# A change to a kernel

A Trainium2 kernel in raw Bass. Each change is traced through the code before it is run; then its result is given, and at the end why.

## The inputs

From the reference program:

~~~python
D_MODEL = 1024
BATCH = 1
SEQ = 512
DEPTH = 1
GMLP_WIDTH = 512
GMLP_GROUPS = 8
GMLP_HEAD = GMLP_WIDTH // GMLP_GROUPS
CHUNK = 128
S5_WIDTH = 256
S5_GROUP_CH = 16
S5_GROUPS = S5_WIDTH // S5_GROUP_CH
S5_STATE = 64
P_TOTAL = 2 * GMLP_WIDTH + S5_WIDTH + 2 * D_MODEL
N_EXPERTS = 16
CAPACITY_FACTOR = 2
EXPERT_FF = 2048
EPS = 1e-6
D_MIX = D_MODEL
D_LRU = D_MIX // 2
LRU_HEADS = 8
LRU_HEAD_DIM = D_LRU // LRU_HEADS
LRU_CONV = 4
LRU_C = 8.0
D_RET = D_MIX - D_LRU
RET_HEADS = 4
RET_HEAD_DIM = D_RET // RET_HEADS
RET_CHUNK = 128
ROPE_BASE = 10000.0
D_IN = 2 * D_LRU + 4 * D_RET
SPLITS = (D_LRU, 2 * D_LRU, 2 * D_LRU + D_RET, 2 * D_LRU + 2 * D_RET, 2 * D_LRU + 3 * D_RET)
D_FF = 3 * D_MODEL
FFN_CONV = 3
NORM_EPS = 1e-6
_drawn_inputs = setup_inputs
def setup_inputs(seed=0):
    out = dict(first_inputs(seed))
    for name, value in second_inputs(seed + 1).items():
        if name != "x":
            out[name + "_2"] = value
    return out
def setup_inputs(seed=0):
    import zlib
    import numpy as np
    out = dict(_drawn_inputs(seed))
    spreads = {}
    factors = {'b_gate': 5.367,
     'gmlp_ln_g': 4.205,
     'gmlp_ln_b': 3.741,
     's5_lam_re': 64.0,
     's5_b_re': 2.79,
     's5_b_im': 2.812,
     's5_c_im': 2.756,
     's5_b_glu': 8.0,
     'norm2_g': 2.862,
     'lru_gate_a_b_2': 29.639,
     'lru_gate_x_b_2': 8.0,
     'ret_norm_gain_2': 3.051,
     'ffn_conv_b_2': 4.537,
     'lru_norm_gain_2': 2.677}
    for name, (base, spread) in spreads.items():
        noise = np.random.default_rng([zlib.crc32(name.encode()), seed]).standard_normal(out[name].shape)
        drawn = base * np.exp(spread * noise) if base else spread * noise
        out[name] = __import__('jax').numpy.asarray(drawn.astype(out[name].dtype))
    for name, factor in factors.items():
        out[name] = (out[name] * factor).astype(out[name].dtype)
    return out
~~~

## The kernel

This version passes the check below. Parts that the changes do not touch are left out, as marked.

~~~python
import math
from contextlib import ExitStack
import concourse.bass as bass
import concourse.mybir as mybir
import numpy as np
from concourse.alu_op_type import AluOpType as ALU
F32 = mybir.dt.float32
F32R = mybir.dt.float32r
U32 = mybir.dt.uint32
ACT = mybir.ActivationFunctionType
AX = mybir.AxisListType
P = 128
SEQ, D = 512, 1024
NT, KD = SEQ // P, D // P
EPS = 1e-6
# ... lines 16 to 21 left out
NJ = FF2 // 512
# ... lines 23 to 34 left out
P_BG, P_GLU, P_LRE, P_LIM, P_DT, P_SD = 48, 64, 66, 82, 98, 114
P_LCV, P_LGB, P_LAM, P_LG, P_RG, P_FF = 130, 150, 158, 162, 166, 170
P_GX = 362
# ... lines 38 to 57 left out
def decay_tables():
    log_g = np.log1p(-np.exp2(-5.0 - np.arange(RH)))
    diff = np.arange(SEQ)[None, :] - np.arange(P)[:, None]
    d = np.where(diff[:, None, :] >= 0, np.exp(np.maximum(diff, 0)[:, None, :] * log_g[None, :, None]), 0.0)
    return (d * HD ** -0.5).astype(np.float32)
def columns(v):
    return v.reshape(-1, P).T
def lay_out(i):
    small = np.zeros((P, NPRM), np.float32)
    gains = [i["norm1_g"], i["norm2_g"], i["final_g"], i["norm1_gain_2"], i["norm2_gain_2"], i["final_norm_gain_2"]]
    small[:, 0:P_BG] = np.concatenate([columns(g.reshape(-1)) for g in gains], 1)
    small[:, P_BG:P_BG + 16] = columns(i["b_gate"][0])
    small[:, P_GLU:P_GLU + 2] = columns(i["s5_b_glu"][0])
    for c, name in ((P_LRE, "s5_lam_re"), (P_LIM, "s5_lam_im")):
        small[:, c:c + SG] = i[name][0].transpose(0, 2, 1).reshape(P, SG)
    small[:, P_DT:P_DT + SG] = np.repeat(i["s5_log_dt"][0], SP_, axis=0)
    for j in range(4):
        small[32 * j:32 * j + SH, P_SD:P_SD + 4] = i["s5_d"][0][j::4].T
    lcv = np.concatenate([i["lru_conv_w_2"][0], i["lru_conv_b_2"]])
    small[:, P_LCV:P_LGB] = lcv.reshape(5, 4, P).transpose(2, 1, 0).reshape(P, 20)
# ... lines 78 to 80 left out
    fcv = np.concatenate([i["ffn_conv_w_2"][0], i["ffn_conv_b_2"]])
    small[:, P_FF:P_GX] = fcv.reshape(4, 2, NJ, 4, P).transpose(4, 2, 1, 3, 0).reshape(P, 32 * NJ)
    small[:, P_GX:NPRM] = i["norm2_g"][0].reshape(2, P, 4).transpose(1, 0, 2).reshape(P, KD)
    s5b = np.stack([i[n][0].transpose(0, 2, 1, 3).reshape(P, SG * SH) for n in ("s5_b_re", "s5_b_im")], 1)
    s5c = np.stack([i[n][0].transpose(0, 3, 1, 2).reshape(P, SG * SH) for n in ("s5_c_re", "s5_c_im")], 1)
    bs = i["gmlp_b_s"][0].reshape(4, 2, P)
    more = {
        "small": small, "s5b": s5b, "s5c": s5c,
        "x_t": i["x"][0].T.reshape(KD, P, SEQ).transpose(1, 0, 2),
        "w_s": i["w_in"][0][:, 1024:1024 + SW].reshape(KD, P, SW).transpose(1, 0, 2),
        "w_down_q": i["w_down"][0][NE - 1].reshape(4, P, 4, 4, 256).transpose(1, 3, 0, 2, 4).reshape(P, 4, XCH),
# ... lines 92 to 97 stand in the diff
class Chain:
    def __init__(self, eng, sem):
        self.eng, self.sem, self.n, self.base = eng, sem, 0, None
    def link(self, ins):
        self.n += 1
        ins.then_inc(self.sem, 1)
        self.eng.wait_ge(self.sem, self.n if self.base is None else self.base + self.n)
    def loop(self, i, n0, per):
        self.base, self.n = i * per, n0
    def after(self, n):
        self.base, self.n = None, n
def group(ap, n0, kt, nn=512):
    step = CH // nn
    return [(ap[k0 * P:min(k0 + step, kt) * P, n0:n0 + nn].rearrange("(k p) n -> p k n", p=P), min(step, kt - k0), nn)
            for k0 in range(0, kt, step)]
# ... lines 113 to 135 left out
def build(nc, w, out):
    ctx = ExitStack()
    with ctx:
        BASE = 16512
        def at(name, shape, dt, off):
            return nc.alloc_sbuf_tensor_at(name, shape, dt, offset=BASE + int(off * 1024))
        sems, chains = {}, {}
        def sem(name):
            if name not in sems:
                sems[name] = ctx.enter_context(nc.semaphore(name))
            return sems[name]
# ... lines 147 to 154 left out
        gains = prm[:, 0:P_BG].rearrange("p (n k) -> p n k", n=6)
        sm = at("sm", [P, 640], F32, 99)
        B = 102
        xt = at("xt", [P, KD, SEQ], F32, B + 89)
# ... lines 159 to 246 left out
        yyh = at("yyh", [P, D], F32R, B + 8)
        yyl = at("yyl", [P, D], F32R, B + 12)
# ... lines 249 to 256 left out
        rA = at("rA", [P, 4, SEQ], F32, B + 64)
        iA = at("iA", [P, 4, SEQ], F32, B + 72)
        dec = at("dec", [P, RH, SEQ], F32, B + 72)
        rot = at("rot", [P, 2, SEQ], F32, B + 80)
        bd = at("bd", [P, 2, 4, P], F32, B + 84)
        gr = at("gr", [P, 4, SEQ], F32, 72)
        ca = at("ca", [P, 4, SEQ], F32, B)
        cv = at("cv", [P, 4, SEQ], F32, B + 8)
# ... lines 265 to 272 stand in the diff
        gxx, gss, rtok = sm[:, 8:16], sm[:, 16:24], sm[:, 24:28]
        vmean = sm[:, 32:48]
        hot = sm[:, 150:198]
        pick = sm[:, 256:384]
        rs = [sm[:, 384 + 128 * j:512 + 128 * j] for j in range(2)]
        def lz(j):
            return sm[:, 200 + 4 * j:204 + 4 * j]
        ps = ctx.enter_context(nc.psum_tensor("ps", [P, 8, 512], F32))
        PP, QQ = 0, 4
        ident = cst[:, C_ID:C_ID + P]
        eps = sm[:, 0:1]
        ones = cst[:, C_ONE:C_ONE + P]
        first = weight_chunks(w)
        NFIRST = len(first)
        NEXP = NFIRST
        NX = 12 * NE
        second = second_chunks(w)
        NFFN = NEXP + len(second)
# ... lines 291 to 296 left out
        def expert_rows(m, i=None):
            e, j = divmod(m, 6)
            first = e if i is None else i * 2 + e
            if j < 4:
                return (wg, wu)[j // 2][bass.ds(first * D + 512 * (j % 2), 512), :].rearrange("(p k) n -> p k n", k=4)
# ... lines 302 to 312 left out
        def load_chunk(sp, n, i=None, chunk=None):
# ... lines 314 to 326 left out
        def make_hi(act, n, i=None, size=CH):
# ... lines 328 to 331 left out
            if used > 0:
                act.wait_ge(sem("pe_used"), num(used, i))
            act.activation(hi[slot][:, 0:size], raw[:, raw_slot(n), 0:size], ACT.Copy).then_inc(sem("hi_done"), 1)
        def make_lo(dve, n, i=None, size=CH):
# ... lines 336 to 339 left out
            if used > 0:
                dve.wait_ge(sem("pe_used"), num(used, i))
            dve.tensor_tensor(lo[slot][:, 0:size], raw[:, raw_slot(n), 0:size], hi[slot][:, 0:size].bitcast(F32),
                              ALU.subtract).then_inc(sem("lo_done"), 1)
        def dense(pe, bank, n0, ktiles, ah, al, token_major, nn=512, i=None, between=None):
            step = CH // nn
            n = n0
            for k0 in range(0, ktiles, step):
# ... lines 348 to 370 left out
                mm.then_inc(sem("pe_used"), 1)
                n += 1
        def chunk_mms(pe, n, bank, k0, nk, ah, al, token_major=False, opens=True, closes=True, by_tile=None, each=None,
                      after={}, lo_behind=False):
# ... lines 375 to 409 left out
            elif each:
                pe.wait_ge(sem("lo_done"), n + 1)
                for m in range(4):
# ... lines 413 to 415 left out
                    if m < 3:
                        mm.then_inc(sem(each), 1)
# ... lines 418 to 428 left out
            mm.then_inc(sem("pe_used"), 1)
        def squares(i):
            return (sq, rb) if i < 2 else (sq2, r4)
        def norm_squares(act, i, x, ready, tiles=range(KD)):
            for k in tiles:
                name, value = ready(k)
                act.wait_ge(sem(name), value)
                act.activation(squares(i)[0][:, k, :], x[:, k, :], ACT.Square).then_inc(sem("nrm_sq"), 1)
        NSQ, NTH = {0: 0, 1: KD, 4: 4 * KD, 5: 5 * KD}, {0: 1, 4: 3, 5: 4}
        def norm_sums(pe, i, bank, tiles=range(KD)):
            for k in tiles:
                pe.wait_ge(sem("nrm_sq"), NSQ[i] + k + 1)
                mm = pe.matmul(ps[:, bank, :], ones, squares(i)[0][:, k, :], start=(k == 0), stop=(k == KD - 1))
                if k == KD - 1:
                    mm.then_inc(sem("nrm_ps"), 1)
        def strip_sums(pe, i, bank):
            for k in range(KD):
                pe.wait_ge(sem("nrm_sq"), NSQ[i] + k + 1)
# ... lines 447 to 449 left out
            mm.then_inc(sem("nrm_ps"), 1)
        def strip(bank, t, c=0):
# ... lines 452 to 457 left out
        def strip_root(act, i, bank):
            act.wait_ge(sem("nrm_ps"), NTH[i])
            act.wait_ge(sem("set_done"), 1)
            act.activation(rs[0], ps[:, bank, 0:P], ACT.Sqrt, scale=1.0 / D, bias=eps).then_inc(sem("nrm_rms"), 1)
        def norm_root(act, i, bank):
            act.wait_ge(sem("nrm_ps"), NTH[i])
            act.wait_ge(sem("set_done"), 1)
            act.activation(squares(i)[1][:], ps[:, bank, :], ACT.Sqrt, scale=1.0 / D, bias=eps) \
                .then_inc(sem("nrm_rms"), 1)
# ... lines 467 to 484 left out
        def gather(pe, k, each=False):
# ... lines 486 to 505 left out
        def first_pe(pe):
# ... lines 507 to 542 left out
            mm.then_inc(sem("pe_used"), 1)
            pe.wait_ge(sem("cst_in"), 16)
            strip_sums(pe, 0, QQ + 3)
            def spread_first():
                pe.wait_ge(sem("rb_done"), 1)
                strip_spread(pe, rs[0], PP, SW)
                pe.transpose(ps[:, PP, SW + P:SW + 2 * P], rs[0], ident).then_inc(sem("rt_ps"), 1)
            chunk_mms(pe, 1, QQ, 0, 4, xh, xl, True, closes=False,
                      after={(0, 1): spread_first, (0, 2): lambda: pe.wait_ge(sem("nrm_rms"), 1)})
# ... lines 552 to 632 left out
        def first_act(act, a):
            act.wait_ge(sem("prm_in"), 16)
            a(TY[:, 2, :], prm[:, P_DT:P_DT + SG], ACT.Exp).then_inc(sem("exp_done"), 1)
            def x_hi(tiles):
                for k in tiles:
                    act.wait_ge(sem(f"x_in{min(k // 2, 2)}"), 16)
                    a(xh[:, k, :], xin[:, k, :], ACT.Copy, scale=gains[:, 0, k:k + 1]).then_inc(sem("xh_done"), 1)
            def half_hi(j, name):
                h = slice(j * CH // 2, (j + 1) * CH // 2)
                a(hi[0][:, h], raw[:, 0, h], ACT.Copy).then_inc(sem(name), 1)
# ... lines 643 to 646 left out
            a(TY[:, 9, :], TY[:, 3, :], ACT.Exp, scale=8.0).then_inc(sem("exp_done"), 1)
# ... lines 648 to 659 left out
            a(rtok, ps[:, PP, SW + P:SW + 2 * P:32], ACT.Copy).then_inc(sem("rt_done"), 1)
            a(rb[:].rearrange("p (t c) -> p t c", t=NT), ps[:, PP:PP + NT, SW:SW + P], ACT.Copy).then_inc(sem("spr_out"), 1)
            act.wait_ge(sem("rt_done"), 1)
            for t in range(NT):
                a(stok[:, t, :], ps[:, PP + t, 0:SW], ACT.Copy, scale=rtok[:, t:t + 1]).then_inc(sem("s_tok"), 1)
            make_hi(act, 3)
            act.wait_ge(sem("pe_used"), 3)
            for t in range(NT):
                a(vg[:, t, :], ps[:, QQ + t, :], ACT.Gelu, scale=rtok[:, t:t + 1]).then_inc(sem("qq_taken"), 1)
            def take_tables(q):
# ... lines 670 to 674 left out
                a(HS[:, q, :], ps[:, PP + 2 + q % 2, 0:15 * SH], ACT.Copy).then_inc(sem("hs_done"), 1)
# ... lines 676 to 678 left out
            a(sblkg[:].rearrange("b (g t h) -> b g t h", g=SG, t=BL),
              sblk[:].rearrange("b (t g h) -> b g t h", t=BL, g=SG), ACT.Copy).then_inc(sem("sblkg_done"), 1)
# ... lines 681 to 686 left out
            def gate(dst, half, second, name, first):
                for m in range(4):
                    act.wait_ge(sem("qq_taken"), first + m + 1)
                    c = P_BG + 8 * second + 4 * half + m
                    a(dst[:, m, :], dst[:, m, :], ACT.Sigmoid, bias=prm[:, c:c + 1]).then_inc(sem(name), 1)
# ... lines 692 to 695 left out
            a(sm[:, 128:132], sm[:, 141:149:2], ACT.Sqrt, bias=eps).then_inc(sem("exp_done"), 1)
# ... lines 697 to 701 left out
            for r in range(2):
                for j in range(2):
                    dps = ps[:, PP + 2 * r + j, :].rearrange("p (g b) -> p g b", b=NB)
                    a(DS[0:64, r, 8 * j:8 * j + 8, :], dps[0:64], ACT.Copy).then_inc(sem("ds_done"), 1)
                    a(DS[64:P, r, 8 * j:8 * j + 8, :], dps[64:P, :, ::-1], ACT.Copy).then_inc(sem("ds_done"), 1)
# ... lines 707 to 710 left out
            for r in range(2):
                a(Sn[0:64, r], DS[0:64, r], ACT.Copy).then_inc(sem("sn_done"), 1)
                a(Sn[64:P, r], DS[64:P, r, :, ::-1], ACT.Copy).then_inc(sem("sn_done"), 1)
# ... lines 714 to 722 left out
            for j, m in enumerate(ZQ):
                act.wait_ge(sem("uz_done"), j + 1)
                a(bah[:, m, :], uT[:, m, :], ACT.Copy).then_inc(sem("part_hi"), 1)
            make_hi(act, 13)
            act.wait_ge(sem("glu_ps"), 1)
            for m in range(2):
                a(sg[:, m, :], ps[:, PP + 2 + m, :], ACT.Sigmoid, bias=prm[:, P_GLU + m:P_GLU + m + 1]).then_inc(sem("sg_done"), 1)
            act.wait_ge(sem("y2_done"), 1)
            for m in range(2):
                a(bbh[:, m, :], sg[:, m, :], ACT.Copy).then_inc(sem("part_hi"), 1)
# ... lines 733 to 736 left out
            def merged(h):
                for m in range(4 * h, 4 * h + 4):
                    act.wait_ge(sem("mg_done"), m + 1)
                    a(xh[:, m, :], ga[h][:, m % 4, :], ACT.Copy).then_inc(sem("mh_hi"), 1)
# ... lines 741 to 745 left out
        def first_dve(dve, L):
            tt, ts, stt = dve.tensor_tensor, dve.tensor_scalar, dve.scalar_tensor_tensor
# ... lines 748 to 757 left out
            dve.memset(eps, EPS).then_inc(sem("set_done"), 1)
# ... lines 759 to 774 left out
            ts(y(7), y(7), -1.0, HALF_PI, ALU.mult, ALU.add).then_inc(sem("set_done"), 1)
# ... lines 776 to 815 left out
            for m in (1, 2, 4):
                if m == 4:
                    dve.wait_ge(sem("nrm_rms"), 1)
                    dve.reciprocal(rs[0], rs[0]).then_inc(sem("rb_done"), 1)
# ... lines 820 to 836 left out
            def outputs(q):
# ... lines 838 to 843 left out
                dve.sem_inc(sem("tab_q"), 1)
            def take(dst, n):
                dve.wait_ge(sem("spr_out"), 1)
                dve.wait_ge(sem("pe_used"), n)
# ... lines 848 to 947 left out
            def merge(h, branch, bank, n, name, gate):
                dve.wait_ge(sem("pe_used"), n)
# ... lines 950 to 976 left out
            dve.wait_ge(sem("pe_used"), 19)
            dve.wait_ge(sem("x2_in"), 16)
            for m in range(4):
                tt(xt[:, m, :], xt[:, m, :], ps[:, PP + m, :], ALU.add).then_inc(sem("x1_done"), 1)
            make_lo(dve, 20)
            for m in range(4):
                if m < 3:
                    dve.wait_ge(sem("x4_ps"), m + 1)
                else:
                    dve.wait_ge(sem("pe_used"), NFIRST)
                tt(xt[:, 4 + m, :], xt[:, 4 + m, :], ps[:, QQ + m, :], ALU.add).then_inc(sem("x1_done"), 1)
        LB, SB, HB, IB = 0, 1, (2, 3), 4
        def routing_pe(pe):
# ... lines 990 to 992 left out
            def turned(t, half):
                if half or t >= 2:
                    pe.wait_ge(sem("hth_done"), 4 * half + t - 1)
                for k in range(4):
                    mm = pe.transpose(ps[:, HB[t % 2], k * P:(k + 1) * P], xt[:, 4 * half + k, t * P:(t + 1) * P], ident)
                mm.then_inc(sem("hT_ps"), 1)
            def logits(k):
# ... lines 1000 to 1002 left out
                pe.wait_ge(sem("nrm_sq"), KD + k + 1)
# ... lines 1004 to 1007 left out
            def first_turned():
                pe.wait_ge(sem("x1_done"), 4)
                turned(0, 0)
                turned(1, 0)
# ... lines 1012 to 1019 left out
            chunk_mms(pe, 20, QQ, 4, 4, xh, xl, opens=False, each="x4_ps",
                      after={0: first_logits, 1: lambda: logits(4), 2: lambda: logits(5)})
# ... lines 1022 to 1068 left out
        def experts_pe(pe):
# ... lines 1070 to 1072 left out
            pe.sem_inc(sem("sc_ps"), KD)
            def pair(i, first=False, last=False):
                for u in range(2):
# ... lines 1076 to 1090 left out
                    def down(c):
                        n = 12 * u + 8 + c
                        half = c // 2
# ... lines 1094 to 1172 left out
        def experts_act(act, a):
            def take_turned(t, half):
                act.wait_ge(sem("hT_ps"), 4 * half + t + 1)
                a(htk[:, t, 512 * half:512 * half + 512].rearrange("p (k m) -> p k m", k=4),
                  ps[:, HB[t % 2], :].rearrange("p (m k) -> p k m", k=4), ACT.Copy).then_inc(sem("hth_done"), 1)
            def square(k):
                act.wait_ge(sem("x1_done"), k + 1)
                a(sqx[:, k, :], xt[:, k, :], ACT.Square).then_inc(sem("nrm_sq"), 1)
# ... lines 1181 to 1188 left out
            a(rtk, ps[:, LB, NE:P:32], ACT.Sqrt, scale=1.0 / D, bias=eps).then_inc(sem("rt_done"), 1)
# ... lines 1190 to 1193 left out
            def take_xe(q, turn):
                act.wait_ge(sem("gx_ps"), turn)
                for k in (2 * q, 2 * q + 1):
                    last = a(xe[:, k, :], ps[:, TB + q % 2, (k % 2) * P:(k % 2 + 1) * P], ACT.Copy,
                             scale=prm[:, P_GX + k:P_GX + k + 1])
# ... lines 1199 to 1201 left out
            def pair(i, last=False, first=False):
                for u in range(2):
# ... lines 1204 to 1213 left out
                    if u == 1 and last:
                        for q in range(4):
                            act.wait_ge(sem("xs_used"), NX - 3 + q)
                            for nn in range(2):
                                o = 64 * nn
                                a(yy[64:P, 256 * q + 128 * nn:256 * q + 128 * nn + 128], ps[o:o + 64, last_bank(q), 0:P], ACT.Copy,
                                  scale=cur[o:o + 64, 1, 1:2]).then_inc(sem("yy_done"), 1)
                            act.wait_ge(sem("yy_done"), YLAST + 2 * (q + 1))
                            a(yyh[:, 256 * q:256 * q + 256], yy[:, 256 * q:256 * q + 256], ACT.Copy).then_inc(sem("part_hi"), 1)
# ... lines 1223 to 1228 left out
                    for h in range(2):
                        o = 64 * h
                        a(yy[64 * u:64 * u + 64, 512 * h:512 * h + 512], ps[o:o + 64, YB, :], ACT.Copy,
                          scale=cur[o:o + 64, u, 1:2]).then_inc(sem("yy_done"), 1)
# ... lines 1233 to 1236 left out
        def experts_dve(dve, L):
            tt, ts = dve.tensor_tensor, dve.tensor_scalar
            dve.sem_inc(sem("sc_taken"), KD + 1)
            for name in ("yy_done", "t1_done"):
                dve.sem_inc(sem(name), 1)
# ... lines 1242 to 1288 left out
            def take_scattered(m, turn):
                dve.wait_ge(sem("sc_ps"), turn)
                tt(xt[:, m, :], xt[:, m, :], ps[:, TB + m % 3, :], ALU.add).then_inc(sem("sc_taken"), 1)
# ... lines 1292 to 1337 left out
            stt = dve.scalar_tensor_tensor
# ... lines 1339 to 1342 left out
            def add_last(m):
                dve.wait_ge(sem("sc_ps"), KD * (NE // 2) + m + 1)
                tt(xt[:, m, :], xt[:, m, :], ps[:, scatter_bank(m), :], ALU.add).then_inc(sem("sc_taken"), 1)
# ... lines 1346 to 1372 left out
        def new_tile(act, m):
            act.wait_ge(sem("sc_taken"), SCS - KD + m + 1)
            act.activation(xh[:, m, :], xt[:, m, :], ACT.Copy, scale=gxx[:, m:m + 1]).then_inc(sem("xh_done"), 1)
            act.activation(sqs[:, m, :], xt[:, m, :], ACT.Square).then_inc(sem("nrm_sq"), 2)
        def second_pe(pe):
            chunk_mms(pe, N2, PP, 0, 4, xh, xl, closes=False, by_tile=("xl_done", KD + 1), lo_behind=True,
                      after={(0, 0): lambda: last_scatter(pe, 3)})
            pe.wait_ge(sem("sc_taken"), SCS - 1)
            pe.wait_ge(sem("gss_done"), 1)
            for k in range(KD):
                pe.wait_ge(sem("nrm_sq"), 2 * KD + 2 * k + 2)
                for t in range(NT):
                    mm = pe.matmul(strip(YB, t), wrg[:, k, :], sqs[:, k, t * P:(t + 1) * P], start=(k == 0), stop=(k == KD - 1))
            mm.then_inc(sem("nrm_ps"), 1)
            def spread_two():
# ... lines 1388 to 1392 left out
                pe.transpose(ps[:, QQ + 1, 0:P], rs[0], ident).then_inc(sem("rt_ps"), 1)
# ... lines 1394 to 1451 left out
            def spread_lru():
                pe.wait_ge(sem("rb_done"), 2)
# ... lines 1454 to 1465 left out
            chunk_mms(pe, N2 + 9, PP, 4, 4, xh, xl, opens=False,
                      after={(0, 0): first_scores, (0, 2): second_scores, (1, 1): second_values})
            pe.wait_ge(sem("o_done"), 2)
            chunk_mms(pe, N2 + 10, QQ, 0, 4, xh, xl, closes=False,
                      after={(0, 1): third_scores, (0, 3): fourth_scores, (1, 3): lru_sum})
            chunk_mms(pe, N2 + 11, QQ, 4, 4, xh, xl, opens=False,
                      after={(0, 0): head_vars, (0, 1): spread_lru, (0, 3): spread_heads})
# ... lines 1473 to 1475 left out
            chunk_mms(pe, N2 + 13, QQ, 0, 4, mh, ml, closes=False)
            pe.wait_ge(sem("mix_lo"), KD)
            chunk_mms(pe, N2 + 14, PP, 4, 4, xh, xl, opens=False)
            chunk_mms(pe, N2 + 15, QQ, 4, 4, xh, xl, opens=False)
            pe.wait_ge(sem("x3_done"), 4)
            chunk_mms(pe, NFFN, PP, 0, 4, xh, xl, closes=False, by_tile=("xl_done", 2 * KD + 1))
            pe.wait_ge(sem("x3_done"), KD)
            strip_sums(pe, 4, QQ + 3)
            def spread_fourth():
                pe.wait_ge(sem("rb_done"), 3)
                strip_spread(pe, rs[0], QQ, P).then_inc(sem("rt_ps"), 1)
            chunk_mms(pe, NFFN + 1, PP, 4, 4, xh, xl, opens=False, by_tile=("xl_done", 2 * KD + 5), after={1: spread_fourth})
            pe.wait_ge(sem("spr_out"), 3)
            for h in range(2):
                chunk_mms(pe, NFFN + 2 + h, QQ, 4 * h, 4, xh, xl, opens=(h == 0), closes=(h == 1))
            def part(n, i, j):
                pe.wait_ge(sem("fy_done"), lin(j, i, 2, -1))
                pe.wait_ge(sem("dn_taken"), lin(j, i, 2, -1))
                dense(pe, PP, n, KD, xh, xl, False, i=i)
                pe.wait_ge(sem("fy_done"), lin(j, i, 2, 0))
                pe.wait_ge(sem("dn_taken"), lin(j, i, 2, 0))
                dense(pe, QQ, n + 2, KD, xh, xl, False, i=i)
            def way_down(n, i, j, jd, opens=True, closes=True):
                pe.wait_ge(sem("act_lo"), lin(j, i, 1, jd - j[0] + 1))
                pe.wait_ge(sem("fy_done"), lin(j, i, 2, 1))
                dense(pe, PP, n, 4, aH[jd % 2], aL[jd % 2], False, i=i)
                pe.wait_ge(sem("fy_done"), lin(j, i, 2, 2))
                dense(pe, QQ, n + 1, 4, aH[jd % 2], aL[jd % 2], False, i=i)
            with pe.Fori(0, NJ // 2 - 1) as i:
                for u in range(2):
                    part(NFFN + 4 + 6 * u, (i, 12), (1 + u, 2))
# ... lines 1507 to 1547 stand in the diff
        def score(h, J):
            b = (4, 0)[h // 2]
            return (ps[:, b, :], ps[:, b + 1, 0:384], ps[:, b + 2, 0:256], ps[:, b + 1, 384:512])[J]
        def weights(h, J):
            o = (0, 512, 896, 1152, 1280)
            return sw[h % 2][:, o[J]:o[J + 1]]
        def second_act(act, a):
            for m in range(4, KD):
# ... lines 1556 to 1560 left out
            a(lz(1), lz(0), ACT.Exp, scale=-1.0).then_inc(sem("lam_step"), 1)
            act.wait_ge(sem("lam_step"), 3)
            a(lz(3), lz(2), ACT.Ln).then_inc(sem("lam_step"), 1)
            act.wait_ge(sem("nrm_ps"), 2)
            a(rs[0], ps[:, YB, 0:P], ACT.Sqrt, scale=1.0 / D, bias=sm[:, 2:3]).then_inc(sem("nrm_rms"), 1)
            make_hi(act, N2 + 3)
            act.wait_ge(sem("rt_ps"), 2)
            for j, dst in ((1, r12), (0, r1)):
                a(dst[:].rearrange("p (t c) -> p t c", t=NT), ps[:, QQ:QQ + 4, 256 + P * j:256 + P * (j + 1)], ACT.Copy) \
                    .then_inc(sem("rms_step"), 1)
            a(rtok, ps[:, QQ + 1, 1:P:32], ACT.Copy).then_inc(sem("rt_done"), 1)
            make_hi(act, N2 + 4)
            act.wait_ge(sem("conv_step"), 1)
            for m in range(4):
                c = P_LCV + 5 * m
                last = a(xc[:, m, :], lx[:, m, :], ACT.Identity, scale=prm[:, c + 3:c + 4], bias=prm[:, c + 4:c + 5])
            last.then_inc(sem("conv_step"), 1)
            act.wait_ge(sem("rt_done"), 3)
            act.wait_ge(sem("pe_used"), N2 + 4)
            for t in range(NT):
                a(v2[:, t, :], ps[:, QQ + t, :], ACT.Copy, scale=rtok[:, t:t + 1]).then_inc(sem("v2_done"), 1)
# ... lines 1582 to 1599 left out
            a(rA[:], rA[:], ACT.Sqrt).then_inc(sem("lru_step"), 1)
            def swap(bank):
                for o, f in ((0, 64), (64, 0)):
                    a(qs[o:o + 64], ps[f:f + 64, bank:bank + 4, :], ACT.Copy).then_inc(sem("swap_done"), 1)
            make_hi(act, N2 + 7)
            act.wait_ge(sem("pe_used"), N2 + 6)
# ... lines 1606 to 1608 left out
            act.wait_ge(sem("pe_used"), N2 + 8)
# ... lines 1610 to 1612 left out
            def take_o(h):
                act.wait_ge(sem("av_ps"), h + 1)
                a(qr[:, h, :], ps[:, VB[h], :], ACT.Copy).then_inc(sem("o_done"), 1)
# ... lines 1616 to 1622 left out
            for m in range(4):
                a(xc[:, m, :], rA[:, m, :], ACT.Square).then_inc(sem("lsq_done"), 1)
            make_hi(act, N2 + 12)
            take_o(3)
            for h in range(RH):
                act.wait_ge(sem("o_done"), h + 1)
                a(kr[:, h, :], qr[:, h, :], ACT.Square).then_inc(sem("csq_done"), 1)
            act.wait_ge(sem("lsum_ps"), 1)
            a(rs[0], ps[:, 0, 0:P], ACT.Sqrt, scale=1.0 / LW, bias=eps).then_inc(sem("lrms_done"), 1)
            act.wait_ge(sem("hvar_ps"), 1)
            a(rs[1], ps[:, 1, P:2 * P], ACT.Sqrt, scale=1.0 / HD, bias=eps).then_inc(sem("hstd_done"), 1)
            act.wait_ge(sem("rt_ps"), 3)
            a(rl[:].rearrange("p (t c) -> p t c", t=NT), ps[:, 0:NT, 2 * P:3 * P], ACT.Copy).then_inc(sem("spr_out"), 1)
            for m in range(4):
                act.wait_ge(sem("mix_done"), m + 1)
                a(mh[:, m, :], rA[:, m, :], ACT.Copy).then_inc(sem("mix_hi"), 1)
# ... lines 1639 to 1642 left out
            for h in range(RH):
                act.wait_ge(sem("mix_done"), 5 + h)
                a(xh[:, 4 + h, :], qr[:, h, :], ACT.Copy).then_inc(sem("mix_hi"), 1)
# ... lines 1646 to 1648 left out
            def new_tiles(tiles):
                for m in tiles:
                    act.wait_ge(sem("x3_done"), m + 1)
                    a(xh[:, m, :], xt[:, m, :], ACT.Copy, scale=gains[:, 4, m:m + 1]).then_inc(sem("xh_done"), 1)
                    a(sq2[:, m, :], xt[:, m, :], ACT.Square).then_inc(sem("nrm_sq"), 1)
            act.wait_ge(sem("pe_used"), N2 + 15)
            new_tiles(range(4))
            make_hi(act, NFFN + 1)
            act.wait_ge(sem("pe_used"), N2 + 16)
# ... lines 1658 to 1660 left out
            a(r4[:].rearrange("p (t c) -> p t c", t=NT), ps[:, QQ:QQ + NT, P:2 * P], ACT.Copy).then_inc(sem("spr_out"), 1)
            def part(n, i, j, down=True):
# ... lines 1663 to 1665 left out
                for b in range(2):
# ... lines 1667 to 1669 left out
                    for m in range(4):
                        last = a((ca, cv)[b][:, m, :], fy[b][:, m, :], ACT.Identity,
                                 scale=fp[:, p, b, m, 2:3], bias=fp[:, p, b, m, 3:4])
# ... lines 1673 to 1678 left out
                if down:
                    make_hi(act, n + 6, i)
                act.wait_ge(sem("prod_done"), lin(j, i, 1, 1))
                a(aH[p][:], ca[:], ACT.Copy).then_inc(sem("act_hi"), 1)
                if down:
                    make_hi(act, n + 7, i)
            part(NFFN, None, (0, 0), down=False)
            with act.Fori(0, NJ // 2 - 1) as i:
# ... lines 1687 to 1703 stand in the diff
            dve.memset(bd[:], 0.0).then_inc(sem("bd_zero"), 1)
            lam = prm[:, P_LAM:P_LAM + 4]
            ts(lz(6), lam, -1.0, 0.0, ALU.mult, ALU.max)
            stt(lz(0), lam, -1.0, lam, ALU.mult, ALU.max).then_inc(sem("lam_step"), 1)
            make_lo(dve, N2 + 2)
            dve.wait_ge(sem("lam_step"), 2)
            ts(lz(2), lz(1), 1.0, None, ALU.add).then_inc(sem("lam_step"), 1)
            dve.wait_ge(sem("lam_step"), 3)
            L(ts(lz(7), lz(2), 1.0, None, ALU.subtract))
            L(ts(lz(8), lz(7), 0.0, None, ALU.is_equal))
# ... lines 1714 to 1716 left out
            L(dve.reciprocal(lz(7), lz(7)))
# ... lines 1718 to 1720 left out
            ts(lz(4), lz(9), 8.0, None, ALU.mult)
            ts(lz(5), lz(9), -8.0, None, ALU.mult).then_inc(sem("lam_step"), 1)
            dve.wait_ge(sem("nrm_rms"), 2)
            dve.reciprocal(rs[0], rs[0]).then_inc(sem("rms_step"), 1)
# ... lines 1725 to 1728 left out
            dve.wait_ge(sem("pe_used"), N2 + 2)
            tt(lx[:], ps[:, PP:PP + 4, :], by_token(r12, 4), ALU.mult).then_inc(sem("conv_step"), 1)
            dve.wait_ge(sem("tab_in"), 16)
# ... lines 1732 to 1759 left out
            stt(rA[:], xc[:], 1.0, rA[:], ALU.add, ALU.mult).then_inc(sem("lru_step"), 1)
# ... lines 1761 to 1776 left out
            dve.wait_ge(sem("pe_used"), N2 + 6)
# ... lines 1778 to 1781 left out
            dve.wait_ge(sem("pe_used"), N2 + 8)
# ... lines 1783 to 1787 left out
            def decay(h):
                dve.wait_ge(sem("tab_in"), 32)
# ... lines 1790 to 1798 left out
            dve.wait_ge(sem("pe_used"), N2 + 10)
# ... lines 1800 to 1808 left out
            dve.reciprocal(rs[0], rs[0]).then_inc(sem("rb_done"), 1)
            dve.wait_ge(sem("hstd_done"), 1)
            dve.reciprocal(rs[1], rs[1]).then_inc(sem("rv_done"), 1)
# ... lines 1812 to 1823 left out
            dve.wait_ge(sem("pe_used"), N2 + 12)
# ... lines 1825 to 1839 left out
            def add(bank, half, name, every):
                for m in range(4):
                    last = tt(xt[:, 4 * half + m, :], xt[:, 4 * half + m, :], ps[:, bank + m, :], ALU.add)
                    if every:
                        last.then_inc(sem(name), 1)
                if not every:
                    last.then_inc(sem(name), 1)
# ... lines 1847 to 1852 left out
            dve.wait_ge(sem("pe_used"), N2 + 15)
# ... lines 1854 to 1856 left out
            dve.wait_ge(sem("pe_used"), N2 + 16)
            add(QQ, 1, "x3_done", True)
            new_rest(range(4, KD))
            dve.wait_ge(sem("nrm_rms"), 3)
            dve.reciprocal(rs[0], rs[0]).then_inc(sem("rb_done"), 1)
            for h in range(2):
                dve.sem_inc(sem("dn_taken"), 1)
            def part(n, i, j, down=True, adds=True):
# ... lines 1865 to 1868 left out
                for b in range(2):
                    dst = (ca, cv)[b]
                    dve.wait_ge(sem("spr_out"), 3)
                    dve.wait_ge(sem("pe_used"), num(n, i, 1, 2 + 2 * b))
# ... lines 1873 to 1876 left out
                    for tap in range(1, 3):
                        if tap == 2:
                            dve.wait_ge(sem("ftap_one"), lin(j, i, 2, b + 1))
                        for m in range(4):
                            last = stt(dst[:, m, tap:], fy[b][:, m, 0:SEQ - tap], fp[:, p, b, m, 2 - tap:3 - tap],
# ... lines 1882 to 1887 left out
                if down and adds:
                    dve.wait_ge(sem("pe_used"), num(n, i, 1, 5))
                    dve.wait_ge(sem("dn_taken"), lin(j, i, 2, 0))
                    add(PP, 0, "dn_taken", False)
# ... lines 1892 to 1897 left out
                tt(aL[p][:], ca[:], aH[p][:].bitcast(F32), ALU.subtract).then_inc(sem("act_lo"), 1)
                if down:
                    make_lo(dve, n + 7, i)
                    if adds:
                        dve.wait_ge(sem("pe_used"), num(n, i, 1, 6))
                        add(QQ, 1, "dn_taken", False)
            part(NFFN, None, (0, 0), down=False)
            with dve.Fori(0, NJ // 2 - 1) as i:
# ... lines 1906 to 1943 stand in the diff
            d(rot[:], w["rotary"]).then_inc(sem("tab_in"), 16)
            sp.wait_ge(sem("bd_zero"), 1)
            for r, name in enumerate(("lru_gate_a_w_2", "lru_gate_x_w_2")):
                for odd in range(2):
                    o = 64 * odd
                    d(bd[o:o + 64, r, :, o:o + 64], w[name][odd::2].rearrange("m i j -> i m j")) \
                        .then_inc(sem("bd_in"), 16)
            for n in range(N2 + 4, N2 + 8):
                load_chunk(sp, n)
            sp.wait_ge(sem("lru_step"), 5)
            d(dec[:], w["decay"]).then_inc(sem("tab_in"), 16)
            for n in range(N2 + 8, NFFN):
                load_chunk(sp, n)
            def part(n, i, j):
                for b in range(2):
                    for h in range(2):
                        load_chunk(sp, n + 2 * b + h, i, ffn_up_chunk(w, lin(j, i, 512, FF2 * b), h))
                for h in range(2):
                    load_chunk(sp, n + 4 + h, i, ffn_down_chunk(w, lin(j, i, 512, -512), h))
            for b in range(2):
                for h in range(2):
                    load_chunk(sp, NFFN + 2 * b + h, None, ffn_up_chunk(w, FF2 * b, h))
# ... lines 1966 to 1977 stand in the diff
        def _(sp):
            d = sp.dma_start
            d(prm[:], w["small"]).then_inc(sem("prm_in"), 16)
            for q in range(2):
                h = slice(q * CH // 2, (q + 1) * CH // 2)
                d(raw[:, 0, h].rearrange("p (k n) -> p k n", k=4), w["w_s"][:, 4 * q:4 * q + 4, :]) \
                    .then_inc(sem(("c0_in", "raw_in0")[q]), 16)
                d(xin[:, 2 * q:2 * q + 2, :], w["x_t"][:, 2 * q:2 * q + 2, :]).then_inc(sem(f"x_in{q}"), 16)
# ... lines 1986 to 2038 left out
            sp.wait_ge(sem("pe_used"), 17)
            d(xt[:], w["x_t"]).then_inc(sem("x2_in"), 16)
# ... lines 2041 to 2046 left out
            sp.wait_ge(sem("pe_used"), NFIRST)
# ... lines 2048 to 2081 left out
        def _(dve):
# ... lines 2083 to 2085 left out
            tt, ts, stt = dve.tensor_tensor, dve.tensor_scalar, dve.scalar_tensor_tensor
# ... lines 2087 to 2104 left out
~~~

## The check

Each version is built for the chip and then run in the instruction-level simulator with its race detector on. The run must end, and the outputs must be finite and agree with the reference within bounds. A version can fail by a data race, a semaphore race, a deadlock, NaN or inf, wrong values, a read of memory that it has not written, or a refusal by the build. The simulator fills memory that was never written with NaN and refuses most reads of bytes that still belong to an earlier tile.

## Change 1, to the kernel above

~~~diff
--- before.py
+++ after.py
@@ -92,6 +92,7 @@
         "gmlp_ws_t": i["gmlp_w_s"][0].transpose(2, 0, 1),
         "gmlp_bs": np.repeat(bs.transpose(1, 0, 2), 64, axis=0),
         "gmlp_ln": np.concatenate([i["gmlp_ln_g"], i["gmlp_ln_b"]]),
+        "final_gain": np.repeat(i["final_norm_gain_2"].reshape(1, D), P, axis=0),
         "consts": constants(), "rotary": rotary_tables(), "decay": decay_tables(),
     }
     return {k: np.ascontiguousarray(v) for k, v in more.items()}
@@ -265,8 +266,10 @@
         aH = [at(f"aH{j}", [P, 4, SEQ], F32R, B + 16 + 8 * j) for j in range(2)]
         aL = [at(f"aL{j}", [P, 4, SEQ], F32R, B + 32 + 8 * j) for j in range(2)]
         fy = [at(f"fy{j}", [P, 4, SEQ], F32, B + 48 + 8 * j) for j in range(2)]
-        xg = at("xg", [P, KD, SEQ], F32, B + 48)
         xo = at("xo", [P, NT, D], F32, B)
+        gfin = at("gfin", [P, D], F32, B + 66)
+        ysq = at("ysq", [P, 512], F32, B + 70)
+        yss, ybias = sm[:, 8:16], sm[:, 16:20]
         r4 = at("r4", [P, SEQ], F32, B + 64)
         sq2 = at("sq2", [P, KD, SEQ], F32, B + 66)
         fp = at("fp", [P, 2, 2, 4, 4], F32, B + 88)
@@ -1507,41 +1510,20 @@
                     way_down(NFFN + 8 + 6 * u, (i, 12), (1 + u, 2), u)
             j = NJ - 1
             part(NFFN + 28, None, (j, 0))
-            def turned(k):
-                pe.wait_ge(sem("xg_done"), k + 1)
+            def x_turned(half):
                 for t in range(NT):
-                    mm = pe.transpose(ps[:, PP + k, t * P:(t + 1) * P], xg[:, k, t * P:(t + 1) * P], ident)
-                mm.then_inc(sem("xT_ps"), 1)
-            def token_sums(n, k):
-                for t in range(NT):
-                    mm = pe.matmul(ps[:, PP, t:t + 1], sq2[:, k, t * P:(t + 1) * P], ones[:, 0:1],
-                                   start=(n == 0 and t == 0), stop=(n == 2 and t == NT - 1))
-                return mm
-            def first_turned():
-                for k in range(4):
-                    turned(k)
-            def first_sums():
-                pe.wait_ge(sem("xo_done"), 1)
-                pe.wait_ge(sem("acc_done"), 1)
-                token_sums(0, 0)
-                turned(4)
-                turned(5)
+                    for c in range(4):
+                        pe.matmul(ps[:, (PP, QQ)[half] + t, c * P:(c + 1) * P], xt[:, 4 * half + c, t * P:(t + 1) * P],
+                                  ident, start=(c == 0), stop=False, is_transpose=True)
             for jd in (j - 1, j):
                 pe.wait_ge(sem("act_lo"), jd + 1)
                 for half in range(2):
                     pe.wait_ge(sem("fy_done"), 2 * j + half + 1)
                     n = NFFN + 32 + 2 * (jd - j + 1) + half
-                    if jd == j and half:
-                        chunk_mms(pe, n, QQ, 0, 4, aH[jd % 2], aL[jd % 2], opens=False, each="x4_ps",
-                                  after={1: first_turned, 2: first_sums})
-                    else:
-                        chunk_mms(pe, n, (PP, QQ)[half], 0, 4, aH[jd % 2], aL[jd % 2], opens=(jd < j), closes=(jd == j))
-            turned(6)
-            pe.wait_ge(sem("acc_done"), 2)
-            token_sums(1, 4)
-            turned(7)
-            pe.wait_ge(sem("nrm_sq"), NSQ[5] + KD)
-            token_sums(2, 7).then_inc(sem("nrm_ps"), 1)
+                    if jd < j:
+                        x_turned(half)
+                    chunk_mms(pe, n, (PP, QQ)[half], 0, 4, aH[jd % 2], aL[jd % 2], token_major=True, opens=False,
+                              closes=(jd == j), each=(None if jd < j else "x4_ps"))
         def lin(j, i, mult, add):
             return mult * j[0] + add if i is None else i[0] * (mult * j[1]) + (mult * j[0] + add)
         VB = (7, 7, 3, 3)
@@ -1687,17 +1669,25 @@
                 for u in range(2):
                     part(NFFN + 4 + 6 * u, (i, 12), (1 + u, 2))
             part(NFFN + 28, None, (NJ - 1, 0))
-            norm_squares(act, 5, xt, lambda k: ("x3_done", KD + k + 1), range(4))
-            for k in range(4):
-                act.wait_ge(sem("xT_ps"), k + 1)
-                a(xo[:, :, k * P:(k + 1) * P], ps[:, PP + k, :].rearrange("p (t d) -> p t d", t=NT), ACT.Copy) \
-                    .then_inc(sem("xo_done"), 1)
-            norm_squares(act, 5, xt, lambda k: ("x3_done", KD + k + 1), range(4, KD))
-            act.wait_ge(sem("nrm_ps"), NTH[5])
-            a(rtok, ps[:, PP, 0:NT], ACT.Sqrt, scale=1.0 / D, bias=eps).then_inc(sem("nrm_rms"), 1)
-            act.wait_ge(sem("xo_done"), 4)
-            act.wait_ge(sem("rb_done"), 4)
+            act.wait_ge(sem("yss_ready"), 1)
+            a(rtok[:, 0:1], eps, ACT.Sqrt)
+            def summed(half, t):
+                if t < 3:
+                    act.wait_ge(sem("x4_ps"), 3 * half + t + 4)
+                else:
+                    act.wait_ge(sem("pe_used"), NFFN + 35 + half)
+                a(ysq[:], ps[:, (PP, QQ)[half] + t, :], ACT.Square, accum_out=yss[:, 4 * half + t:4 * half + t + 1]) \
+                    .then_inc(sem("yss_done"), 1)
             for t in range(NT):
+                summed(0, t)
+            act.wait_ge(sem("yss_ready"), 2)
+            for t in range(NT):
+                summed(1, t)
+                act.wait_ge(sem("yss_done"), NT + t + 1)
+                a(rtok[:, t:t + 1], yss[:, 4 + t:5 + t], ACT.Sqrt, scale=1.0 / D, bias=ybias[:, t:t + 1]) \
+                    .then_inc(sem("nrm_rms"), 1)
+                act.wait_ge(sem("y0_done"), t + 1)
+                act.wait_ge(sem("rb_done"), 4 + t)
                 a(xo[:, t, 0:512], xo[:, t, 0:512], ACT.Copy, scale=rtok[:, t:t + 1]).then_inc(sem("xo_done"), 1)
         def second_dve(dve, L):
             tt, ts, stt = dve.tensor_tensor, dve.tensor_scalar, dve.scalar_tensor_tensor
@@ -1906,38 +1896,22 @@
                 for u in range(2):
                     part(NFFN + 4 + 6 * u, (i, 12), (1 + u, 2))
             part(NFFN + 28, None, (NJ - 1, 0), adds=False)
-            dve.wait_ge(sem("dn_taken"), 2 * NJ - 2)
-            dve.wait_ge(sem("pe_used"), NFFN + 35)
-            add(PP, 0, "x3_done", True)
-            def gained(k):
-                dve.wait_ge(sem("x3_done"), KD + k + 1)
-                ts(xg[:, k, :], xt[:, k, :], gains[:, 5, k:k + 1], None, ALU.mult).then_inc(sem("xg_done"), 1)
-            def summed(k0, k):
-                dve.wait_ge(sem("nrm_sq"), NSQ[5] + k + 1)
-                L(tt(sq2[:, k0, :], sq2[:, k0, :], sq2[:, k, :], ALU.add))
-            for k in range(4):
-                gained(k)
-            for k in range(1, 4):
-                summed(0, k)
-            dve.sem_inc(sem("acc_done"), 1)
-            for m in range(4):
-                if m < 3:
-                    dve.wait_ge(sem("x4_ps"), 3 + m + 1)
+            dve.memset(yss, 0.0).then_inc(sem("yss_ready"), 1)
+            dve.wait_ge(sem("tab_in"), 48)
+            for t in range(NT):
+                if t < 3:
+                    dve.wait_ge(sem("x4_ps"), t + 4)
                 else:
-                    dve.wait_ge(sem("pe_used"), NFFN + 36)
-                tt(xt[:, 4 + m, :], xt[:, 4 + m, :], ps[:, QQ + m, :], ALU.add).then_inc(sem("x3_done"), 1)
-                gained(4 + m)
-                if 1 <= m < 3:
-                    summed(4, 4 + m)
-                if m == 2:
-                    dve.sem_inc(sem("acc_done"), 1)
-            dve.wait_ge(sem("nrm_rms"), NTH[5])
-            L(dve.reciprocal(rtok, rtok))
-            dve.sem_inc(sem("rb_done"), 1)
-            dve.wait_ge(sem("xT_ps"), KD)
+                    dve.wait_ge(sem("pe_used"), NFFN + 35)
+                tt(xo[:, t, 0:512], ps[:, PP + t, :], gfin[:, 0:512], ALU.mult).then_inc(sem("y0_done"), 1)
+            dve.wait_ge(sem("yss_done"), NT)
+            ts(ybias, yss[:, 0:NT], 1.0 / D, EPS, ALU.mult, ALU.add).then_inc(sem("yss_ready"), 1)
             for t in range(NT):
-                ts(xo[:, t, 512:D].rearrange("p (m d) -> p m d", m=4), ps[:, QQ:QQ + 4, t * P:(t + 1) * P],
-                   rtok[:, t:t + 1], None, ALU.mult).then_inc(sem("xs_done"), 1)
+                dve.wait_ge(sem("nrm_rms"), NTH[5] + t)
+                dve.reciprocal(rtok[:, t:t + 1], rtok[:, t:t + 1]).then_inc(sem("rb_done"), 1)
+                dve.wait_ge(sem("rb_done"), 4 + t)
+                stt(xo[:, t, 512:D], ps[:, QQ + t, :], rtok[:, t:t + 1], gfin[:, 512:D], ALU.mult, ALU.mult) \
+                    .then_inc(sem("xs_done"), 1)
         def second_loads(sp):
             d = sp.dma_start
             sp.wait_ge(sem("sc_taken"), SCS)
@@ -1966,12 +1940,14 @@
             with sp.Fori(0, NJ // 2 - 1) as i:
                 for u in range(2):
                     part(NFFN + 4 + 6 * u, (i, 12), (1 + u, 2))
+            sp.wait_ge(sem("nrm_ps"), NTH[4])
+            d(gfin[:], w["final_gain"]).then_inc(sem("tab_in"), 16)
             part(NFFN + 28, None, (NJ - 1, 0))
             for h in range(2):
                 load_chunk(sp, NFFN + 34 + h, None, ffn_down_chunk(w, 512 * (NJ - 1), h))
             for t in range(NT):
                 sp.wait_ge(sem("xs_done"), t + 1)
-                sp.wait_ge(sem("xo_done"), 4 + t + 1)
+                sp.wait_ge(sem("xo_done"), t + 1)
                 d(out[t * P:(t + 1) * P, :], xo[:, t, :]).then_inc(sem("out_done"), 16)
             sp.wait_ge(sem("out_done"), 16 * NT)
         @block.sync
~~~

### Trace

1. Hunks in order.
   - `lay_out`: adds `final_gain`, [128, 1024] fp32.
   - Allocation: drops `xg`. Adds `gfin` (4 KiB at B+66), `ysq` (2 KiB at B+70), `yss` = `sm[:, 8:16]` and `ybias` = `sm[:, 16:20]`.
   - PE tail: replaces the output transposes and token sums with `x_turned`, which puts the residual into PP/QQ. The last four down chunks become token-major, with `each="x4_ps"` on the last two.
   - ACT tail: squares from PSUM with `accum_out`, four roots, scaling of `xo[:, t, 0:512]`.
   - DVE tail: memset of `yss`, product with `gfin`, `ybias`, reciprocals, `stt` for the second half.
   - SP: loads `gfin`, and waits `xo_done` at t+1.

2. Meaning of the `lay_out` row. The old code multiplied by `gains[:, 5]`, which is `final_norm_gain_2`. The new row repeats the same vector on all partitions, so a token-major product by `gfin` is the same gain. The code that declares inputs from this dictionary is left out.

3. Is the space for `gfin` and `ysq` free? `r4` holds B+64..66 and ends where `gfin` starts. `gfin` takes 66..70 and `ysq` 70..72, both inside `sq2` (66..82). `sq2`'s last reader is `strip_sums(pe, 4, QQ + 3)`, whose last matmul increments `nrm_ps`. Increments: norm 0 gives 1, the second phase gives 2, norm 4 gives 3. SP waits `NTH[4]` = 3 before the DMA. `rA` (64..72) is older than those squares. In the FFN, `ca`, `cv`, `aH`, `aL` and `fy` end at B+64, and `fp` starts at B+88. No printed access meets the new tiles.

4. `tab_in`: rotary 16, decay 32, gain 48. DVE has passed its wait for 32 before `nrm_ps` can be 3, so the gain's increments cannot satisfy that wait. The wait for 48 needs the whole gain DMA.

5. Is `xt` final when PE transposes it? The removed DVE wait was `dn_taken >= 2*NJ-2`. DVE starts `dn_taken` at 2 and adds 2 per j from 1 to NJ-2, which gives 2NJ-2 = 10 with NJ = 6. PE's own `part(NFFN + 28, None, (j, 0))` waits `lin(j, i, 2, 0)` = 10 before its QQ products. The transposes come later on PE, and DVE writes `xt` no more because of `adds=False`. Ordered. The adds cover slices 0..NJ-3, and the tail supplies NJ-2 and NJ-1, so each slice counts once.

6. Are the PP/QQ banks free? Before `x_turned(0)` PE waits `fy_done >= 2j+1` = 11, and before `x_turned(1)` it waits 12. These are the two takes of part j from PP and QQ. Closed by those waits.

7. Written bits. Per bank t, c=0 has `start=True`: it clears the bank's bits and writes columns 0:128. For c=1..3 `start=False` meets clear bits, so it overwrites and sets. The Trainium skill's PSUM page says that 1- and 2-byte transposes never accumulate and clear bits, but that an fp32 transpose did set the bits. `xt` is F32 and so is `ps`. The later chunks have `opens=False` and therefore add onto the residual. The shapes agree: the stationary operand is `xt` [features, tokens], the moving operand is `ident`, and the output is [tokens, features].

8. Layout. Bank PP+t column c*128+d holds feature 128c+d of token 128t+row; QQ holds features 512 and up. A down chunk `h` has 512 output features, and `token_major=True` gives one bank per token tile, so the columns match. Whether the `each` branch honours `token_major` stands in lines 413 to 415 and the helpers before them, which are left out. The printed part of that branch shows four groups, an `m < 3` increment and `pe_used` at the end. Earlier `each` callers used the default layout. This stays an open risk.

9. Semaphore counts. `x4_ps` is 3 after chunk 20. Chunk NFFN+34 gives 4, 5, 6 and chunk NFFN+35 gives 7, 8, 9. DVE waits t+4 for t = 0, 1, 2, and `pe_used` NFFN+35 for t=3. ACT waits `3*half+t+4`, or `pe_used` NFFN+35+half. All agree. Waiting for `lo_done` at the head of chunk 34 needs `make_lo` of n+6, which DVE's `part` does before the tail.

10. Are `xo` writes safe over `ca`/`cv`? DVE writes `xo[:, 0, 0:512]` after `x4_ps >= 4`. PE reached that only after `act_lo >= NJ`, raised by the `aL` subtraction, which itself read `ca` and the `aH` copy. The product of `ca` and `cv` comes before both. Ordered.

11. The accumulators. DVE memsets `yss`, `yss_ready` 1, and ACT waits for it. `summed(0, t)` gives `yss_done` 1..4. DVE waits 4, forms `ybias` = sum/D + EPS, and raises `yss_ready` to 2. ACT waits 2, then t=0: `yss_done` 5, root, `nrm_rms` 4. DVE waits `NTH[5]+0` = 4, inverts, `rb_done` 4; both engines wait 4. Last trip: `yss_done` 8, `nrm_rms` 7, `rb_done` 7. `sqrt(yss/D + ybias)` is the root of the full mean square plus eps. No cycle: DVE issues its four products and `ybias` before needing `nrm_rms`.

12. `ysq` is rewritten by ACT for t=0..3 with no wait on its own semaphore, and the dummy `a(rtok[:, 0:1], eps, ACT.Sqrt)` precedes the real root. Nobody reads `ysq`, and ScalarE is strict FIFO by the Trainium skill. Could write-after-write on one engine be a race? The page gives the measured same-engine hazard as a read after a write, and no such read exists here. The real root follows a wait on a later ACT instruction's `yss_done`.

13. Both engines at one bank. ACT `summed(0, t)` and DVE `tt(xo[:, t, 0:512], ps[:, PP + t, :], ...)` wait for the same `x4_ps` value (for t=3 the same `pe_used` value) and nothing orders them. The skill's PSUM page says that even reads against reads by ScalarE and VectorE in one bank collide on the chip. Both are reads, so no data depends on their order, but a checker that counts bank conflicts would stop here. The RoPE section has both engines wait for `pe_used` N2+6 and N2+8, but the DVE reads there are left out, so they settle nothing. For the second half ACT reads QQ+t first, and DVE's `stt` waits `nrm_rms` raised after it, so it is ordered.

14. Operands: `stt` takes one PSUM tensor, a [P,1] scalar and SBUF `gfin`, legal on DVE. `tt` has one PSUM input. The ACT Square reads PSUM and writes fp32 SBUF. In-place ACT scaling waits `y0_done` t+1. SP waits `xs_done` and `xo_done` at t+1, each raised once per t, so each row block is stored complete.

15. Weighing. Every value and count closes. The riskiest new access is the accumulation onto transposed residual banks, closed by `start=(c == 0)` with fp32 operands and by the `dn_taken` wait. Remaining doubts are the unordered pair of reads of bank PP+t, then the unseen `each` branch with `token_major`. A race detector needs a write to see a data race, so a pass is more likely than not; the strongest alternative is a bank conflict.

Verdict before the run: it passes the check (chance of passing: 69 in 100).

### Result

The version failed with a data race.

~~~text
PsumBankConflict: PSUM bank conflict (core 0): Activation READ(ps) and the earlier DVE READ(ps) both use PSUM bank 0, partitions 0-31, and nothing orders them: the earlier instruction is DVE instruction #882 and engine Activation is only synchronized with DVE instructions through #881.
Prior Instruction I-7947 : DVE TensorTensor wait:S[x4_ps]>=4 out=[dt.float32@xo_177_set:[[4096, 128], [1, 512]]] in=[dt.float32@ps_set:[[4096, 128], [1, 512]], dt.float32@gfin_178_set:[[1024, 128], [1, 512]]] op=AluOpType.mult  update:S[y0_done]++1
Current Instruction I-6516 : ACT Activation wait:S[x4_ps]>=4 out=[dt.float32@ysq_179_set:[[512, 128], [1, 512]], dt.float32@sm_60_set+8:[[640, 128], [1, 1]]] in=[dt.float32@ps_set:[[4096, 128], [1, 512]], 0, 1, 0] func=ActivationFunctionType.Square  update:S[yss_done]++1
~~~

## Trying a fix

Step 13 found this fault. DVE #882 (I-7947, `xo` product) and ACT I-6516 (`summed(0, 0)`, Square) both wait only for `x4_ps` >= 4 and read bank 0; ACT is synchronized through #881 only. Each first-half Square must also wait for `y0_done` at t+1.

~~~diff
--- before.py
+++ after.py
@@ -1680,4 +1680,5 @@
                     .then_inc(sem("yss_done"), 1)
             for t in range(NT):
+                act.wait_ge(sem("y0_done"), t + 1)
                 summed(0, t)
             act.wait_ge(sem("yss_ready"), 2)
~~~

`y0_done` t+1 means that DVE has finished with bank PP+t, so all four pairs are ordered. The four products need no result of these Squares, so no cycle forms, and no count changes. The QQ reads are ordered by `nrm_rms`. Remaining risks are a fault hidden behind this one: wrong values from the unseen `each` branch, the accumulation onto transposes, or the rewrites of `ysq`. Chance of passing: 80 in 100.

The patched version failed with a data race.

~~~text
RaceCondition: Single-core race (core 0)
WRITE(ysq_179) without proper synchronization with prior op WRITE(ysq_179) which is Activation instruction #515, but this WRITE is only synchronized with Activation instructions through #513.
Prior Instruction I-6517 : ACT Activation wait:S[x4_ps]>=4 out=[dt.float32@ysq_179_set:[[512, 128], [1, 512]], dt.float32@sm_60_set+8:[[640, 128], [1, 1]]] in=[dt.float32@ps_set:[[4096, 128], [1, 512]], 0, 1, 0] func=ActivationFunctionType.Square  update:S[yss_done]++1
Current Instruction I-6520 : ACT Activation wait:S[x4_ps]>=5 out=[dt.float32@ysq_179_set:[[512, 128], [1, 512]], dt.float32@sm_60_set+9:[[640, 128], [1, 1]]] in=[dt.float32@ps_set+512:[[4096, 128], [1, 512]], 0, 1, 0] func=ActivationFunctionType.Square  update:S[yss_done]++1
~~~

### A second try, on top of the first

The first fault is gone: the check passed `summed(0, 0)` and now shows a second one that it hid. I-6517 is ACT #515, the Square of t=0; I-6520 is the Square of t=1. Both write all 512 columns of `ysq`, and the second is synchronized with ACT only through #513. Its waits are `x4_ps` >= 5 and `y0_done` >= 2, neither of which follows #515. Change 1 set it off with one `ysq` for every tile; step 12 excused the rewrite by FIFO order. A repair can wait for the previous Square's own `yss_done`: 1, 2 and 3 before t=1, 2 and 3. In the second half, `yss_ready` 2 follows `yss_done` 4, and each later Square follows the wait for `yss_done` at `NT + t + 1`, so those need no edit. Waiting costs no space, unlike more scratch.

~~~diff
--- before.py
+++ after.py
@@ -1681,4 +1681,6 @@
             for t in range(NT):
                 act.wait_ge(sem("y0_done"), t + 1)
+                if t > 0:
+                    act.wait_ge(sem("yss_done"), t)
                 summed(0, t)
             act.wait_ge(sem("yss_ready"), 2)
~~~

Before tile t, exactly t Squares have raised `yss_done`, so each rewrite of `ysq` follows the completion of the one before. ACT waits only for its own earlier work, so no cycle forms, and later increments come after these waits. The dummy root is covered by the same completions. What remains is a hidden fault in values: `token_major` in the unseen `each` branch, or sums added onto transposed residuals. Chance of passing: 82 in 100.

The patched version passed the check.

The pass shows that the two added waits close both reported races, and that the values agree; the patched version was not run on a chip. The wait for `y0_done` removes the bank conflict itself. The wait for `yss_done` meets the check's rule on rewrites of `ysq`; as far as the printed lines show, it only quiets the check, since nothing reads those bytes.

## Why change 1 failed

The deciding rule is in the PSUM page of the Trainium skill: two different engines in one bank and 32-partition quadrant at once collide, reads against reads included. Either reader may be the one that waits.

Before the change the tail kept them apart. DVE's `add(PP, 0, "x3_done", True)` led through `xg_done` to PE's `turned(k)`, and ACT read `ps[:, PP + k, :]` only after `xT_ps`.

The second fault has its own rule. The check wants a second write of the same bytes ordered after the completion of the first, even on one engine (TensorE's matmuls apart) and even where nobody reads the bytes. Off TensorE, program order is not enough for it.

A chip would likely be harmed when the reads overlap: the page reports `PSUM_COLLISION`, status 1004, and mostly wrong data for colliding readers. For `ysq` no harm to the outputs is shown, since no printed line reads it.

The trace in hindsight. Step 13 reached the exact pair, stated the rule and then waved it away: "Both are reads, so no data depends on their order". Either order would give the same data, but without an order the reads may overlap, and the same page says that colliding reads mostly return wrong data. It then made the result depend on whether a checker counts bank conflicts. Step 15 repeated the slip with "a race detector needs a write to see a data race".

The printed code was enough: both engines take the bank on the same `x4_ps` count, and ACT waited for `y0_done` only after all four first-half Squares.

Step 12 saw that `ysq` is rewritten "with no wait on its own semaphore" and excused it because no read follows. The second run reported exactly those writes, and the patched version passes with a wait between them. The doubt in step 8 about `token_major` in the `each` branch did not come true, nor did the risk that step 15 names in the sums added onto transposes. The counts in steps 4, 5, 9 and 11 hold on recounting.

To carry over. When a change makes two different engines use one PSUM bank and quadrant, look for waits, direct or through another engine, that order the two accesses. Two unordered reads by different engines are a conflict even though neither writes. To pass the check, order the rewrites of a scratch tile by one engine (TensorE's matmuls apart) too, even if nobody reads it; a wait that already follows the earlier write is enough.
